# A change to a kernel

A Trainium2 kernel in raw Bass. Each change is traced through the code before it is run; then its result is given, and at the end why.

## The inputs

From the reference program:

~~~python
D_MODEL = 1024
BATCH = 1
SEQ = 512
DEPTH = 2
NORM_EPS = 1e-6
D_FF = 2816
D_MIX = D_MODEL
MLA_HEADS = 8
MLA_NOPE_DIM = 64
MLA_ROPE_DIM = 32
MLA_V_DIM = 64
MLA_QK_DIM = MLA_NOPE_DIM + MLA_ROPE_DIM
MLA_Q_RANK = 256
MLA_KV_RANK = 128
MLA_WIDTH = MLA_HEADS * MLA_V_DIM
ROPE_THETA = 10000.0
Q_BLOCK = 128
CONV_WIDTH = D_MIX // 4
CONV_KERNEL = 31
HY_WIDTH = D_MIX - MLA_WIDTH - CONV_WIDTH
HY_ORDER = 2
HY_SHORT_KERNEL = 3
HY_EMB_DIM = 33
HY_FILTER_DIM = 64
HY_FAST_DECAY_PCT = 0.3
HY_SLOW_DECAY_PCT = 1.5
HY_DECAY_TARGET = 1e-2
HY_FILTER_OUT = HY_ORDER * 2 * HY_WIDTH
IN_MLA_Q = MLA_Q_RANK
IN_MLA_KV = MLA_KV_RANK
IN_MLA_KPE = MLA_ROPE_DIM
IN_CONV = 2 * CONV_WIDTH
IN_HY = (HY_ORDER + 1) * HY_WIDTH
OFF_Q = 0
OFF_KV = OFF_Q + IN_MLA_Q
OFF_KPE = OFF_KV + IN_MLA_KV
OFF_CONV = OFF_KPE + IN_MLA_KPE
OFF_HY = OFF_CONV + IN_CONV
IN_COLS = OFF_HY + IN_HY
DEPTH_2 = 1
MEM_LEN = 256
HEAD_DIM = 64
NSA_HEADS = 16
NSA_KV_GROUPS = 4
CMP_LEN = 32
CMP_STRIDE = 16
def setup_inputs(seed=0):
    out = dict(first_inputs(seed))
    for name, value in second_inputs(seed + 1).items():
        if name != "x":
            out[name + "_2"] = value
    return out
def setup_inputs(seed=0):
    import zlib
    import numpy as np
    out = dict(_drawn_inputs(seed))
    spreads = {}
    factors = {'conv_ln_b': 2.895,
     'hy_filt_freq': 5.54,
     'g_mix_2': 3.128,
     'cmp_pos_k_2': 64.0,
     'cmp_pos_v_2': 64.0,
     'b_rg_a_2': 33.855,
     'b_rg_i_2': 8.0,
     'g_mem_2': 8.0,
     'g_mlp_2': 10.204,
     'g_final_2': 8.065,
     'conv_b_2': 3.632}
    for name, (base, spread) in spreads.items():
        noise = np.random.default_rng([zlib.crc32(name.encode()), seed]).standard_normal(out[name].shape)
        drawn = base * np.exp(spread * noise) if base else spread * noise
        out[name] = __import__('jax').numpy.asarray(drawn.astype(out[name].dtype))
    for name, factor in factors.items():
        out[name] = (out[name] * factor).astype(out[name].dtype)
    return out
~~~

## The kernel

This version passes the check below. Parts that the changes do not touch are left out, as marked.

~~~python
import math
from contextlib import ExitStack
import numpy as np
import concourse.bass as bass
from concourse import mybir
F32 = mybir.dt.float32
F32R = mybir.dt.float32r
I32 = mybir.dt.int32
ALU = mybir.AluOpType
ACT = mybir.ActivationFunctionType
AX = mybir.AxisListType
P = 128
T = 512
TB = T // P
D = 1024
KC = D // P
F = 2816
PARTS = (12, 10)
DEPTH = 2
EPS = 1e-6
HEADS, NOPE, ROPE, VDIM = 8, 64, 32, 64
QK = NOPE + ROPE
QRANK, KVRANK = 256, 128
TAPS = 31
CONVC = 256
HYC = 256
HYF = 64
EMB = 33
MEM = 256
HEADS2, GROUPS = 16, 4
HD = 64
NCMP = (T - 32) // 16 + 1
CPAD = 32
XHEADS = 4
PARTS2 = (12, 12, 8)
RING = 4
SPLIT = 2
SLOT = 12 * P
MAGIC = 1.5 * 2.0 ** 23
TWO_PI = (6.28125, 1.93500518798828125e-3, 3.0199159819567e-7)
NEG = -1e30
FLOOR = -1e29
LAYER_COLS = [("g_ffn1", 8), ("g_mix", 8), ("g_q", 2), ("g_kv", 1), ("conv_w", 2 * TAPS), ("conv_b", 2),
              ("ln_g", 2), ("ln_b", 2), ("short_w", 18), ("short_b", 6), ("fb", 3), ("freq", 1),
              ("hy_d", 4), ("g_out", 8), ("g_ffn2", 8)]
LAST_COLS = [("g_final1", 8), ("g_mix2", 8), ("conv_w2", 32), ("conv_b2", 8), ("b_a", 8), ("b_i", 8),
             ("lam", 8), ("g_mem", 8), ("g_mlp", 8), ("g_final2", 8), ("pos_k", 16), ("pos_v", 16),
             ("eps", 1), ("npad", 4), ("padfloor", 4), ("invf", 1)]
def column_places():
    at, places = 0, {}
    for layer in range(DEPTH):
        for name, n in LAYER_COLS:
            places[name, layer] = at
            at += n
    for name, n in LAST_COLS:
        places[name] = at
        at += n
    return places, at
# ... lines 59 to 61 left out
    def add(k, n):
        out.append((k, first[k], n))
        first[k] += n
    def ffn(parts, per):
        for part in parts:
            add(8, per * part)
            add(part, 8)
    for _ in range(DEPTH):
# ... lines 70 to 81 left out
class Walk:
    def __init__(self):
        self.n = self.m = self.aux = self.sq = self.norm = self.full = self.split = 0
        self.tables = self.hid = self.rope = self.unit = self.part = self.item = self.vec = self.act = self.loads = self.sums = self.gate = 0
    def gemm(self):
        self.n += 1
        self.m += 1
        return self.n - 1, self.m - 1
    def small(self):
        self.aux += 1
        self.m += 1
        return self.aux - 1, self.m - 1
    def bank(self):
        self.m += 1
        return self.m - 1
def at_turn(base, per, i):
    return base if i is None else i * per + base
def build(nc, d):
    places, ncols = column_places()
    plan, _ = stream()
    ctx = ExitStack()
    with ctx:
        base0 = (nc.sbuf_base + 31) // 32 * 32
        def place(name, shape, dt, at):
            return nc.alloc_sbuf_tensor_at(name, shape, dt, offset=base0 + at)
        K1 = 1024
        KB2 = T * 4
        X_AT, U_AT, RING_AT = 0, 16 * K1, 48 * K1
        H_AT = 96 * K1
        TMP_AT = 144 * K1
        ROPE_AT = 166 * K1
        SMALL_AT = 170 * K1
# ... lines 114 to 137 left out
        R_AT = 175 * K1
        def mid(name, shape, at, dt=F32):
            return place(name, shape, dt, at)
# ... lines 141 to 146 left out
        PADW = T + TAPS - 1
# ... lines 148 to 162 left out
        idft = mid("idft", [P, 2, TB, T], U_AT)
        v_tok = mid("v_tok", [P, TB, HYC], U_AT + 16 * K1)
        y_spec = mid("y_spec", [P, TB, 2, HYC], U_AT + 20 * K1)
        prod = [mid(f"prod{i}", [P, 2, HYC], U_AT + (28 + 2 * i) * K1) for i in range(2)]
        qn, kvn = hm_q[:, 0:2, :], hm_q[:, 2:3, :]
        q_all = mid("q_all", [P, HEADS, T], H_AT + 6 * K1)
        k_all = mid("k_all", [P, HEADS, T], H_AT + 22 * K1)
        v_all = mid("v_all", [P, TB, T], H_AT + 38 * K1)
        kpe_r = mid("kpe_r", [P, T], H_AT + 46 * K1)
        w_qb = mid("w_qb", [P, 2, HEADS * QK], R_AT + 8 * K1)
        w_kvb = mid("w_kvb", [P, 2, T], R_AT + 16 * K1)
        pt = [mid(f"pt{i}", [P, 1, TB, P], U_AT + 2 * i * K1) for i in range(2)]
        y2 = mid("y2", [P, KC, T], R_AT)
        gm0 = mid("gm0", [P, KC, T], R_AT + 16 * K1)
        w_ra = mid("w_ra", [P, 2, KC, P], H_AT)
        xpad = [mid(f"xpad{i}", [P, T + 3], H_AT + 8 * K1 + i * 2080) for i in range(2)]
        xc = [mid(f"xc{i}", [P, T], H_AT + (13 + 2 * i) * K1) for i in range(2)]
        rs = mid("rs", [P, T], H_AT + 17 * K1)
        isg = mid("isg", [P, T], H_AT + 19 * K1)
        th = mid("th", [P, T], H_AT + 21 * K1)
        sqt = mid("sqt", [P, T], H_AT + 23 * K1)
        gel = mid("gel", [P, T], H_AT + 25 * K1)
        gm1 = mid("gm1", [P, T], H_AT + 27 * K1)
        rw = mid("rw", [P, T], H_AT + 29 * K1)
        ra = mid("ra", [P, T], H_AT + 31 * K1)
        ru = mid("ru", [P, T], H_AT + 33 * K1)
        rh = mid("rh", [P, T], H_AT + 35 * K1)
        lamt = mid("lamt", [P, 8, KC], H_AT + 37 * K1)
        mem_t = mid("mem_t", [P, KC, MEM], R_AT + 20 * K1)
        mem_hi = mid("mem_hi", [P, KC, MEM], H_AT + 8 * K1, F32R)
        mem_lo = mid("mem_lo", [P, KC, MEM], H_AT + 16 * K1, F32R)
        kx = mid("kx", [P, 2, MEM], H_AT + 24 * K1)
        vx = mid("vx", [P, 2, MEM], H_AT + 26 * K1)
        qx = mid("qx", [P, 2, T], H_AT + 28 * K1)
        ox = mid("ox", [P, 2, T], H_AT + 32 * K1)
        w_xo = mid("w_xo", [P, 2, D], H_AT + 36 * K1)
        gm2 = [mid(f"gm2{i}", [P, T], H_AT + (44 + 2 * i) * K1) for i in range(2)]
# ... lines 200 to 209 left out
        prob2 = [mid(f"prob2{i}", [P, 2, T], U_AT + 4 * i * K1) for i in range(4)]
        pt2 = [mid(f"pt2{i}", [P, 2, TB, P], H_AT + (40 + 4 * i) * K1) for i in range(2)]
        k_cmp = mid("k_cmp", [P, GROUPS, 2, CPAD], TMP_AT + 10 * KB2)
        v_cmp = mid("v_cmp", [2 * CPAD, GROUPS, 2, HD], TMP_AT + 2 * KB2)
        gates = mid("gates", [P, TB, 48], TMP_AT + 3 * KB2)
        cmask = mid("cmask", [P, TB, CPAD], TMP_AT + 3 * KB2 + 768)
        causal = mid("causal", [P, P], TMP_AT + 3 * KB2 + 1280)
        cos_c = mid("cos_c", [HD, 2, GROUPS * NCMP], TMP_AT + 8 * KB2 + 768)
        out_t = mid("out_t", [P, KC, T], H_AT)
        psum = ctx.enter_context(nc.psum_tensor("psum", [P, 8 * T], F32))
        banks = [psum[:, T * i:T * i + T] for i in range(8)]
        ring = banks[0:4]
        score = [psum[:, T * i:T * i + 2 * T].rearrange("p (b n) -> p b n", b=2) for i in (4, 2)]
        product = banks[0:2]
        turned = banks[6:8]
        def sem(name):
            return ctx.enter_context(nc.semaphore(name))
        w_loaded = [sem(f"w_loaded{i}") for i in range(RING)]
        w_hi_ready = sem("w_hi_ready")
        w_split = sem("w_split")
        gemm_done = sem("gemm_done")
        aux_done = sem("aux_done")
        taken = [sem(f"taken{i}") for i in range(4)]
        sq_ready = sem("sq_ready")
        sq_used = sem("sq_used")
        sum_done = sem("sum_done")
        rinv_ready = sem("rinv_ready")
        gate_ready = sem("gate_ready")
        hid_full = sem("hid_full")
        u_full = sem("u_full")
        u_hi_ready = sem("u_hi_ready")
# ... lines 241 to 243 left out
        dve_link = sem("dve_link")
        vec_ready = sem("vec_ready")
        act_ready = sem("act_ready")
# ... lines 247 to 262 left out
        block = ctx.enter_context(nc.Block())
        def col(name, layer, k, rows=P):
            c = places[(name, layer) if layer is not None else name] + k
            return cols[0:rows, c:c + 1]
        def wait_taken(eng, m, i=None):
            eng.wait_ge(taken[m % 4], at_turn(m // 4 + 1, 1, i))
        def weights(n, k):
            hi = w_hi[n % SPLIT][:, 0:k * P].rearrange("p (k n) -> p k n", n=P)
            lo = w_lo[n % SPLIT][:, 0:k * P].rearrange("p (k n) -> p k n", n=P)
            return hi, lo
        SINES = (5, 7, 9)
        ORDER = range(TB)
        KEEP = [full[0], full[1], full[2], sg[0]]
        def unit(**kw):
            kw["rows"] = slice(0, P) if kw["kind"] == "cmp" else \
                slice(HD * (kw["head"] % 2), HD * (kw["head"] % 2) + HD)
            kw["closes"] = kw["kind"] == "cmp" or kw["head"] % 2 == 1 and kw["i"] == ORDER[-1]
            kw["opens"] = kw["kind"] == "cmp" or kw["head"] % 2 == 0 and kw["i"] == ORDER[0]
            kw["chunks"] = [(t, 2 * CPAD) for t in range(TB)] if kw["kind"] == "cmp" else \
                [(c, P) for c in range(kw["n"] // P)]
            return kw
        def mla_units():
            return [unit(head=h, i=i, kind="plain", scale=QK ** -0.5, n=T, keep=KEEP, pt=pt,
                         qk=[(0, q_all[0:QK, h, P * i:P * i + P], k_all[0:QK, h, :])],
                         v=[[v_all[:, j, VDIM * h:VDIM * h + VDIM] for j in range(TB)]])
                    for h in range(HEADS) for i in ORDER]
        def cross_units():
            return [unit(head=h, i=i, kind="plain", scale=HD ** -0.5, n=MEM, keep=KEEP, pt=ptx,
                         qk=[(0, qx[HD * (h % 2):HD * (h % 2) + HD, h // 2, P * i:P * i + P],
                              kx[HD * (h % 2):HD * (h % 2) + HD, h // 2, :])],
                         v=[[vx[:, j, HD * h:HD * h + HD] for j in range(MEM // P)]])
                    for h in range(XHEADS) for i in ORDER]
# ... lines 295 to 317 left out
        def parts_of(units, s):
            return sum(len(u["v"]) for u in units[0:max(s, 0)])
        TURN, VALUES = 3, 4
# ... lines 321 to 328 left out
                def load(j, i=None):
                    slot = (n + j) % RING
                    if i is not None or n + j >= RING:
                        sp.wait_ge(w_split, at_turn(n + j - RING + 1, RING, i))
                    index = first + j if i is None else i * RING + (first + j)
                    block_ = src[bass.ds(index, 1)].rearrange("o p f -> (o p) f")
                    sp.dma_start(w_raw[slot][:, 0:k * P], block_).then_inc(w_loaded[slot], 16)
# ... lines 336 to 350 left out
        def _(pool):
            n = 0
            for k, first, count in plan:
                def split(j, i=None):
# ... lines 355 to 361 left out
                    if i is not None or m >= SPLIT:
                        pool.wait_ge(gemm_done, at_turn(m - SPLIT + 1, RING, i))
                        if i is not None:
                            pool.sem_inc(pool_tick, 1)
                    pool.tensor_scalar(hi, raw, 1.0, 1.0, ALU.mult, ALU.mult).then_inc(w_hi_ready, 1)
                    pool.wait_ge(w_hi_ready, at_turn(m + 1, RING, i))
                    pool.tensor_tensor(lo, raw, hi.bitcast(F32), ALU.subtract).then_inc(w_split, 1)
                if count % RING:
                    for j in range(count):
# ... lines 371 to 379 left out
        def _(pe):
            w = Walk()
            def open_bank(m, i=None):
                if i is not None or m >= 4:
                    pe.wait_ge(taken[m % 4], at_turn(m // 4, 1, i))
                return ring[m % 4]
            def multiply(n, out, k, rhs_hi, rhs_lo, i=None, ready=None, order=None):
                pe.wait_ge(w_split, at_turn(n + 1, RING, i))
                hi, lo = weights(n, k)
                for s, c in enumerate(order or range(k)):
                    if ready is not None:
                        ready(s)
                    pe.matmul(out, hi[:, c, :], rhs_hi(c), start=(s == 0), stop=False)
                    pe.matmul(out, hi[:, c, :], rhs_lo(c), start=False, stop=False)
                    mm = pe.matmul(out, lo[:, c, :], rhs_hi(c), start=False, stop=(s == k - 1))
                mm.then_inc(gemm_done, 1)
            def of_u(ready=None):
                n, m = w.gemm()
                multiply(n, open_bank(m)[:, :], KC, lambda c: u_hi[:, c, :], lambda c: u_lo[:, c, :],
                         ready=ready)
            def u_arrives(c):
                pe.wait_ge(u_ready, w.split - KC + c + 1)
            def norm(tiles, size=T, split=True):
                m = w.bank()
                out = open_bank(m)
                for c in range(tiles):
                    pe.wait_ge(sq_ready, w.sq + 1)
                    pe.matmul(out[:, 0:size], ones[:, :], sq[w.sq % 2][:, 0:size], start=(c == 0),
                              stop=(c == tiles - 1)).then_inc(sq_used, 1)
                    w.sq += 1
                w.full += tiles
                w.norm += 1
                if split:
                    w.split += tiles
            def norm_x(split=True):
                m = w.bank()
                out = open_bank(m)
                w.sq += KC
                pe.wait_ge(sq_used, w.sq)
                pe.matmul(out[:, :], ones[:, :], std[:, :], start=True, stop=True).then_inc(sum_done, 1)
                w.full += KC
                w.norm += 1
                if split:
                    w.split += KC
            def looped(count, body):
                for j in range(4):
                    body(j, None)
                with pe.Fori(1, count // 4) as i:
                    for j in range(4):
                        body(j, i)
                w.n += count
                w.m += count
            def ffn(parts, per):
                for p, part in enumerate(parts):
                    def up(j, i):
                        ready = u_arrives if i is None and j == 0 and p == 0 else None
                        multiply(w.n + j, open_bank(w.m + j, i)[:, :], KC, lambda c: u_hi[:, c, :],
                                 lambda c: u_lo[:, c, :], i, ready)
                    looped(per * part, up)
                    def down(j, i):
                        ready = (lambda c: pe.wait_ge(h_ready, w.hid + c + 1)) if i is None and j == 0 else None
                        multiply(w.n + j, open_bank(w.m + j, i)[:, :], part, lambda c: h_hi[:, c, :],
                                 lambda c: h_lo[:, c, :], i, ready)
# ... lines 443 to 498 left out
            def rope_product(raw, rows, cols_, m_raw):
                a, m = w.small()
                out = open_bank(m)
                if m_raw is not None:
                    wait_taken(pe, m_raw)
                pe.matmul(out[0:rows, 0:cols_], rot[0:rows, 0:rows], raw, start=True,
                          stop=True).then_inc(aux_done, 1)
                w.rope += 1
            def mixer(layer):
                norm_x()
                w.loads += 4
                for k in range(14):
                    of_u(u_arrives if k == 0 else None)
                    if k in SINES:
# ... lines 513 to 517 left out
                        else:
                            pe.wait_ge(act_ready, w.act + l)
                            lhs, rhs = f_w23[:, l - 1, :], f_h[(l - 1) % 2][:, :]
                        pe.matmul(open_bank(m)[0:HYF, :], lhs, rhs, start=True, stop=True).then_inc(aux_done, 1)
                w.act += 3
                w.vec += 3
                pe.wait_ge(act_ready, w.act)
                for t in range(TB):
                    for o in range(2):
                        a, m = w.small()
                        pe.matmul(open_bank(m)[:, :], f_h[0][:, P * t:P * t + P],
                                  f_w4[:, T * o:T * o + T], start=True, stop=True).then_inc(aux_done, 1)
                outs = [open_bank(w.bank()) for _ in range(2)]
                for t in range(TB):
# ... lines 532 to 567 left out
                for o in range(2):
                    v0 = w.vec
                    if o == 1:
                        pe.wait_ge(vec_ready, v0)
                    jobs = []
                    for t in range(TB):
# ... lines 574 to 594 left out
                    for c in range(2):
                        a, m = w.small()
                        out = open_bank(m)
                        for j in range(TB):
                            if c == 0:
                                pe.wait_ge(vec_ready, v0 + j + 1)
                            for part in range(2):
                                mm = pe.matmul(out[:, :], y_spec[:, j, part, P * c:P * c + P],
# ... lines 603 to 609 left out
                for t in range(TB):
                    a, m = w.small()
                    pe.matmul(open_bank(m)[:, :], kvn[:, 0, P * t:P * t + P], w_kvb[:, 1, :], start=True,
                              stop=True).then_inc(aux_done, 1)
                norm(2, split=False)
                for h in range(0, HEADS, 2):
                    a, m = w.small()
                    pe.matmul(open_bank(m)[:, :], w_kvb[:, 0, NOPE * h:NOPE * h + P], kvn[:, 0, :],
                              start=True, stop=True).then_inc(aux_done, 1)
                rope_product(hm_q[0:QK, 3, :], QK, T, None)
                prev = None
# ... lines 621 to 639 left out
                def project(j, i):
                    ready = u_arrives if i is None and j == 0 else None
                    multiply(w.n + j, open_bank(w.m + j, i)[:, :], KC, lambda c: u_hi[:, c, :],
                             lambda c: u_lo[:, c, :], i, ready, order=(4, 5, 6, 7, 0, 1, 2, 3))
# ... lines 644 to 650 left out
                ffn(PARTS, 2)
                if layer == 0:
                    w.vec += 2
                    w.act += 2
                mixer(layer)
                norm_x()
                ffn(PARTS, 2)
            norm_x(split=False)
            norm(KC)
            w.loads += 2
            w.vec += 1
            w.act += 2
            for t in range(KC):
                for k in range(3):
                    of_u(u_arrives if t == 0 and k == 0 else None)
                w.vec += 1
                if t == 0:
                    pe.wait_ge(small_in, 16 * w.loads)
                pe.wait_ge(vec_ready, w.vec)
                for k in range(2):
                    a, m = w.small()
                    pe.matmul(open_bank(m)[:, :], w_ra[:, k, t, :], xc[t % 2][:, :], start=True,
                              stop=True).then_inc(aux_done, 1)
                w.act += 2
                w.vec += 1
            w.loads += 1
            for k in range(2):
                of_u()
            norm(KC, size=MEM)
            for k in range(2):
                n, m = w.gemm()
                multiply(n, open_bank(m)[:, 0:MEM], KC, lambda c: mem_hi[:, c, :],
                         lambda c: mem_lo[:, c, :], ready=u_arrives if k == 0 else None)
            for k in range(2):
                n, m = w.gemm()
                out = open_bank(m)
                pe.wait_ge(w_split, n + 1)
                hi, lo = weights(n, KC)
                for tc in range(2):
                    for c in range(KC):
                        for q, (a_, b_) in enumerate(((mem_hi, hi), (mem_lo, hi), (mem_hi, lo))):
                            mm = pe.matmul(out[:, P * tc:P * tc + P], a_[:, c, P * tc:P * tc + P], b_[:, c, :],
                                           start=(c == 0 and q == 0), stop=(c == KC - 1 and q == 2),
                                           skip_group_check=True)
                mm.then_inc(gemm_done, 1)
            attention(cross_units())
            pe.wait_ge(small_in, 16 * w.loads)
# ... lines 698 to 774 left out
            def project2(j, i):
                ready = u_arrives if i is None and j == 0 else None
                multiply(w.n + j, open_bank(w.m + j, i)[:, :], KC, lambda c: u_hi[:, c, :],
                         lambda c: u_lo[:, c, :], i, ready)
# ... lines 779 to 783 left out
        def _(act):
            w = Walk()
            def done(n, i=None):
                act.wait_ge(gemm_done, at_turn(n + 1, 4, i))
            def take(dst, src, m, func=ACT.Copy, **kw):
                return act.activation(dst, src, func, **kw).then_inc(taken[m % 4], 1)
            def small_load(dst, src):
                act.dma_start(dst, src).then_inc(small_in, 16)
                w.loads += 1
            def to_high(dst):
                act.wait_ge(u_full, w.full + 1)
                act.activation(dst, full[w.split % 3][:, 0:dst.shape[-1]], ACT.Copy).then_inc(u_hi_ready, 1)
                w.full += 1
                w.split += 1
            def norm(srcs, dim, ready, highs=None, size=T, between=None):
# ... lines 799 to 814 left out
                else:
                    for dst in highs:
                        to_high(dst)
            def norm_x(ready, scaled_later=False, split=True, over_operands=False):
                for c in range(KC):
                    ready(c)
# ... lines 821 to 841 left out
            def high_tiles(a=0, b=KC):
                return [u_hi[:, c, :] for c in range(a, b)]
            def x_updated(c):
                wait_taken(act, w.m - KC + c)
            def looped(count, per, body):
                body(None)
                with act.Fori(1, count // per) as i:
                    body(i)
# ... lines 850 to 865 left out
                    def turn(i):
                        for c in range(4 // per):
                            chunk(i, c)
# ... lines 869 to 912 left out
            def small_done(a):
                act.wait_ge(aux_done, a + 1)
            def mixer(layer):
                norm_x(x_updated)
                if layer == 0:
                    act.wait_ge(vec_ready, w.vec + 1)
                    act.activation(sinq[0:QK, :], f_a[0:QK, :], ACT.Sin).then_inc(act_ready, 1)
                    act.wait_ge(vec_ready, w.vec + 2)
                    act.activation(cosq[0:QK, :], f_n[0:QK, :], ACT.Sin).then_inc(act_ready, 1)
                    w.vec += 2
                    w.act += 2
# ... lines 924 to 931 left out
                for k in range(14):
# ... lines 933 to 940 left out
                    if k in SINES:
                        l = SINES.index(k)
                        w.small()
                        act.wait_ge(vec_ready, w.vec + l + 1)
                        act.activation(f_h[l % 2][:, :], f_a[0:HYF, :], ACT.Sin).then_inc(act_ready, 1)
                w.vec += 3
                w.act += 3
# ... lines 948 to 964 left out
                for j in range(TB):
# ... lines 966 to 969 left out
                    elif j == 1:
                        norm([y_conv[:, t, :] for t in range(2)], CONVC,
                             lambda t: act.wait_ge(vec_ready, v0 + 1 + t))
                        w.full -= 2
                        for t in range(2):
                            act.wait_ge(vec_ready, v0 + 3 + t)
                            act.activation(y_conv[:, t, :], y_conv[:, t, :], ACT.Silu,
                                           bias=col("ln_b", layer, t)).then_inc(act_ready, 1)
                        w.act += 2
                    elif j == 2:
# ... lines 980 to 983 left out
                for o in range(2):
# ... lines 985 to 993 left out
                    if o == 0:
                        norm([y_conv[:, t, :] for t in range(2)], CONVC, lambda t: act.wait_ge(act_ready, w.act))
                    w.aux += 2
                    w.m += 2
# ... lines 998 to 1029 left out
                def convolutions_high():
                    act.wait_ge(u_full, w.full)
                    for c in range(4):
                        src = y_conv[:, c, :] if c < 2 else hy[:, 2 + c, :]
                        act.activation(u_hi[:, 4 + c, :], src, ACT.Copy).then_inc(u_hi_ready, 1)
                    w.split += 4
# ... lines 1036 to 1046 left out
                ffn(PARTS, 2)
                mixer(layer)
                norm_x(x_updated, scaled_later=True, over_operands=True)
                ffn(PARTS, 2)
            norm_x(x_updated, split=False)
            u0 = w.full
            norm([x[:, c, :] for c in range(KC)], D, lambda c: act.wait_ge(u_full, u0 - KC + c + 1), high_tiles())
            small_load(w_ra[:, :, :, :], d["w_ra"])
            small_load(mem_t[:, :, :], d["mem_t"])
            act.activation(lamt[:, 0, :], cols[:, places["lam"]:places["lam"] + KC], ACT.Abs)\
               .then_inc(act_ready, 1)
            act.wait_ge(act_ready, w.act + 1)
            act.activation(lamt[:, 1, :], lamt[:, 0, :], ACT.Exp, scale=-1.0).then_inc(act_ready, 1)
            w.act += 2
            w.vec += 1
            for t in range(KC):
                n, m = w.gemm()
                done(n)
                if t >= 2:
                    act.wait_ge(vec_ready, w.vec - 3)
                take(xpad[t % 2][:, 3:T + 3], ring[m % 4][:, :], m)
                n, m = w.gemm()
                done(n)
                act.wait_ge(vec_ready, w.vec)
                take(gel[:, :], ring[m % 4][:, :], m, ACT.Gelu_apprx_tanh)
                n, m = w.gemm()
                done(n)
                take(gm1[:, :], ring[m % 4][:, :], m, ACT.Sigmoid)
                w.vec += 1
                for k, (dst, b) in enumerate(((rs, "b_a"), (isg, "b_i"))):
                    a, m = w.small()
                    small_done(a)
                    take(dst[:, :], ring[m % 4][:, :], m, ACT.Sigmoid, bias=col(b, None, t))
                    if k == 0:
                        m_r = m
                wait_taken(act, m_r)
                act.activation(th[:, :], rs[:, :], ACT.Tanh, scale=lamt[:, 7, t:t + 1]).then_inc(act_ready, 1)
                act.wait_ge(act_ready, w.act + 1)
                act.activation(sqt[:, :], th[:, :], ACT.Sqrt).then_inc(act_ready, 1)
                w.act += 2
                w.vec += 1
            act.wait_ge(vec_ready, w.vec)
            act.wait_ge(small_in, 16 * w.loads)
            small_load(w_xo[:, :, :], d["w_xo"])
            for k in range(2):
                n, m = w.gemm()
                done(n)
                take(qx[:, k, :], ring[m % 4][:, :], m)
            norm([mem_t[:, c, :] for c in range(KC)], D, lambda c: None, [mem_hi[:, c, :] for c in range(KC)],
                 size=MEM)
            for k in range(2):
                n, m = w.gemm()
                done(n)
                take(kx[:, k, :], ring[m % 4][:, 0:MEM], m)
            for k in range(2):
                n, m = w.gemm()
# ... lines 1103 to 1182 left out
            for c in range(KC):
                act.activation(u_hi[:, c, :], y2[:, c, :], ACT.Copy).then_inc(u_hi_ready, 1)
            w.split += KC
            w.n += 8
# ... lines 1187 to 1191 left out
        def _(dve):
            w = Walk()
            links = [0]
            def step(ins):
                links[0] += 1
                ins.then_inc(dve_link, 1)
                return links[0]
            def link(ins):
                dve.wait_ge(dve_link, step(ins))
            def done(n, i=None):
                dve.wait_ge(gemm_done, at_turn(n + 1, 4, i))
            def small_done(a):
                dve.wait_ge(aux_done, a + 1)
            def arrived(ins):
                w.vec += 1
                return ins.then_inc(vec_ready, 1)
            def norm(srcs, gains, outs=None, lows=None, highs=None, size=T, signal=None, gathered=False):
                m = w.bank()
# ... lines 1210 to 1220 left out
                for c in range(count + 1):
# ... lines 1222 to 1230 left out
                    if c >= 1 and outs is None:
                        dve.wait_ge(u_hi_ready, w.split + c)
                        dve.tensor_tensor(lows[c - 1], full[(w.split + c - 1) % 3][:, 0:size],
                                          highs[c - 1].bitcast(F32), ALU.subtract).then_inc(u_ready, 1)
                w.full += count
                if outs is None:
                    w.split += count
            def x_tiles():
                return [x[:, c, :] for c in range(KC)]
            def norm_x(name, layer, gathered=True):
                norm(x_tiles(), lambda c: col(name, layer, c), lows=[u_lo[:, c, :] for c in range(KC)],
                     highs=[u_hi[:, c, :] for c in range(KC)], gathered=gathered)
            def pass_over_x(scale, gains=None, over_operands=False):
                def scaled(c):
                    if w.split + c >= 3:
                        dve.wait_ge(u_ready, w.split + c - 2)
                    if w.hid:
                        dve.wait_ge(hid_full, w.hid)
                    dve.tensor_scalar(full[(w.split + c) % 3][:, :], x[:, c, :], gains(c), None,
                                      ALU.mult).then_inc(u_full, 1)
                def low(c):
                    dve.wait_ge(u_hi_ready, w.split + c + 1)
                    dve.tensor_tensor(u_lo[:, c, :], full[(w.split + c) % 3][:, :],
                                      u_hi[:, c, :].bitcast(F32), ALU.subtract).then_inc(u_ready, 1)
# ... lines 1255 to 1294 left out
            def looped(turns, body):
                body(None)
                with dve.Fori(1, turns) as i:
                    body(i)
            def add_to_x(scale):
                def turn(i):
                    for j in range(4):
                        m = w.m + j
                        tile = x[:, j, :] if i is None else \
                            x[:, bass.ds(i * 4 + j, 1), :].rearrange("p o t -> p (o t)")
                        done(w.n + j, i)
                        dve.scalar_tensor_tensor(tile, ring[m % 4][:, :], scale, tile, ALU.mult,
                                                 ALU.add).then_inc(taken[m % 4], 1)
                looped(2, turn)
                w.n += 8
                w.m += 8
# ... lines 1311 to 1341 left out
                    def turn(i):
                        for c in range(4 // per):
                            chunk(i, c)
# ... lines 1345 to 1357 left out
            def reduce_angle(a, n):
                link(dve.tensor_scalar(n, a, 1.0 / (2.0 * math.pi), MAGIC, ALU.mult, ALU.add))
                link(dve.tensor_scalar(n, n, MAGIC, None, ALU.subtract))
                for part in TWO_PI:
                    link(dve.scalar_tensor_tensor(a, n, -part, a, ALU.mult, ALU.add))
            def clamp_angle(a):
                return dve.tensor_scalar(a, a, 3.1415925, -3.1415925, ALU.min, ALU.max)
# ... lines 1365 to 1454 left out
            def mixer(layer):
                def c(name, k, rows=P):
                    return col(name, layer, k, rows)
# ... lines 1458 to 1528 left out
                for t in range(TB):
                    for o in range(2):
                        a, m = w.small()
                        small_done(a)
                        dve.tensor_tensor(filt[:, o, t, :, :].rearrange("p b c -> p (b c)"), ring[m % 4][:, :],
                                          decay[:, t, :], ALU.mult).then_inc(taken[m % 4], 1)
                    for m_ in (m - 1, m):
                        wait_taken(dve, m_)
# ... lines 1537 to 1546 left out
                for o, m in enumerate(sums_at):
                    dve.reciprocal(rk[:, o, :], ring[m % 4][:, 0:HYC]).then_inc(taken[m % 4], 1)
                for m in sums_at:
                    wait_taken(dve, m)
                for j in range(TB):
                    for part in range(2):
# ... lines 1553 to 1555 left out
                        if part == 0:
                            step(dve.tensor_tensor(spec[:, :, j, 2, :], src, rk, ALU.mult))
                        dve.tensor_tensor(spec[:, :, j, part, :], src, rk, ALU.mult).then_inc(taken[m % 4], 1)
                    m_spec = m
                    if j == 0:
# ... lines 1561 to 1589 left out
                for o in range(2):
                    w.aux += TB
                    w.m += TB
                    for j in range(TB):
# ... lines 1594 to 1599 left out
                        dve.tensor_tensor(prod[1][:, :, :], src, spec[:, o, j, 1:3, :], ALU.mult)\
                           .then_inc(taken[m % 4], 1)
                        dve.wait_ge(dve_link, links[0])
                        step(dve.tensor_tensor(y_spec[:, j, 0, :], prod[0][:, 0, :], prod[0][:, 1, :],
# ... lines 1604 to 1612 left out
                    for ch in range(2):
# ... lines 1614 to 1616 left out
                        dve.scalar_tensor_tensor(tmp, hy[:, 2 * o + ch, :], c("hy_d", 2 * o + ch),
                                                 ring[m % 4][:, :], ALU.mult, ALU.add).then_inc(taken[m % 4], 1)
                        wait_taken(dve, m)
                        arrived(dve.tensor_tensor(hy[:, 2 * o + 2 + ch, :], tmp, hy[:, 2 * o + 2 + ch, :],
# ... lines 1621 to 1643 left out
                for k in range(4):
                    src = y_conv[:, k, :] if k < 2 else hy[:, 2 + k, :]
                    dve.wait_ge(u_hi_ready, w.split + 1)
                    dve.tensor_tensor(u_lo[:, 4 + k, :], src, u_hi[:, 4 + k, :].bitcast(F32),
                                      ALU.subtract).then_inc(u_ready, 1)
                    w.split += 1
                norm([y_mla[:, k, :] for k in range(4)], lambda k: c("g_out", k),
# ... lines 1651 to 1663 left out
            w.act += 2
            dve.wait_ge(act_ready, w.act)
            lam = cols[:, places["lam"]:places["lam"] + KC]
            e, s, t_, z, p = (lamt[:, k, :] for k in (1, 2, 3, 4, 5))
            link(dve.tensor_scalar(t_, e, 2.0, None, ALU.add))
            link(dve.reciprocal(t_, t_))
            link(dve.tensor_tensor(s, e, t_, ALU.mult))
            link(dve.tensor_tensor(z, s, s, ALU.mult))
            link(dve.tensor_scalar(p, z, 1.0 / 17, 1.0 / 15, ALU.mult, ALU.add))
            for k in (13, 11, 9, 7, 5, 3, 1):
                link(dve.tensor_tensor(p, p, z, ALU.mult))
                link(dve.tensor_scalar(p, p, 1.0 / k, None, ALU.add))
            link(dve.tensor_tensor(p, p, s, ALU.mult))
            link(dve.tensor_scalar(t_, lam, -1.0, 0.0, ALU.mult, ALU.max))
            link(dve.scalar_tensor_tensor(t_, p, 2.0, t_, ALU.mult, ALU.add))
            link(dve.tensor_scalar(lamt[:, 7, :], t_, 4.0, None, ALU.mult))
            for k in range(2):
                link(dve.memset(xpad[k][:, 0:3], 0.0))
            w.vec += 1
            dve.sem_inc(vec_ready, 1)
            for t in range(KC):
                n, m = w.gemm()
                wait_taken(dve, m)
                src, acc = xpad[t % 2], xc[t % 2]
                link(dve.tensor_scalar(acc[:, :], src[:, 0:T], col("conv_w2", None, 4 * t),
                                       col("conv_b2", None, t), ALU.mult, ALU.add))
                for k in range(1, 4):
                    ins = dve.scalar_tensor_tensor(acc[:, :], src[:, k:k + T], col("conv_w2", None, 4 * t + k),
                                                   acc[:, :], ALU.mult, ALU.add)
                    if k < 3:
                        link(ins)
                    else:
                        arrived(ins)
                w.gemm()
                _, m_g = w.gemm()
                w.small()
                a, m_i = w.small()
                dve.wait_ge(act_ready, w.act + 1)
                link(dve.tensor_scalar(rw[:, :], th[:, :], 1.0, None, ALU.add))
                link(dve.reciprocal(rw[:, :], rw[:, :]))
                link(dve.tensor_scalar(ra[:, :], th[:, :], -1.0, 1.0, ALU.mult, ALU.add))
                link(dve.tensor_tensor(ra[:, :], ra[:, :], rw[:, :], ALU.mult))
                dve.wait_ge(act_ready, w.act + 2)
                link(dve.scalar_tensor_tensor(ru[:, :], sqt[:, :], 2.0, rw[:, :], ALU.mult, ALU.mult))
                wait_taken(dve, m_i)
                link(dve.tensor_tensor(ru[:, :], ru[:, :], isg[:, :], ALU.mult))
                link(dve.tensor_tensor(ru[:, :], ru[:, :], acc[:, :], ALU.mult))
                link(dve.tensor_tensor_scan(rh[:, :], ra[:, :], ru[:, :], 0.0, ALU.mult, ALU.add))
                link(dve.tensor_tensor(rh[:, :], rh[:, :], gel[:, :], ALU.mult))
                wait_taken(dve, m_g)
                arrived(dve.tensor_tensor(y2[:, t, :], rh[:, :], gm1[:, :], ALU.mult))
                w.act += 2
            dve.wait_ge(small_in, 16 * w.loads)
            w.loads += 1
            w.n += 2
            w.m += 2
            norm([mem_t[:, k, :] for k in range(KC)], lambda k: col("g_mem", None, k),
                 lows=[mem_lo[:, k, :] for k in range(KC)], highs=[mem_hi[:, k, :] for k in range(KC)], size=MEM)
            w.n += 4
            w.m += 4
            attention(cross_units(), lambda tile, src: dve.tensor_copy(ox[:, tile, :], src))
            for t in range(KC):
                _, m_g = w.gemm()
                a, m = w.small()
                wait_taken(dve, m_g)
                small_done(a)
                dve.tensor_tensor(sq[t % 2][:, :], ring[m % 4][:, :], gm2[t % 2][:, :], ALU.mult)\
                   .then_inc(taken[m % 4], 1)
                wait_taken(dve, m)
                arrived(dve.tensor_tensor(y2[:, t, :], y2[:, t, :], sq[t % 2][:, :], ALU.add))
# ... lines 1734 to 1780 left out
            def merge(tile, src):
                link(dve.tensor_tensor(sq[0][:, :], src, gm0[:, tile, :], ALU.mult))
                return dve.tensor_tensor(y2[:, tile, :], y2[:, tile, :], sq[0][:, :], ALU.add)
# ... lines 1784 to 1786 left out
            for c in range(KC):
                dve.wait_ge(u_hi_ready, w.split + 1)
                dve.tensor_tensor(u_lo[:, c, :], y2[:, c, :], u_hi[:, c, :].bitcast(F32),
                                  ALU.subtract).then_inc(u_ready, 1)
                w.split += 1
            pass_over_x(1.0, lambda k: col("g_mlp", None, k), over_operands=True)
# ... lines 1793 to 1796 left out
def _blocks(w, k):
    n = w.shape[1] // P
    return w.reshape(k, P, n, P).transpose(2, 1, 0, 3).reshape(n, P, k * P)
def _rows(v):
    return np.ascontiguousarray(v).reshape(-1, P).T
def _pad_rows(v):
    out = np.zeros((P, v.shape[1]), np.float32)
    out[:v.shape[0]] = v
    return out
def shape_constants():
# ... lines 1807 to 1821 left out
    def tables(pos, rows):
        ang = (inv2[:, None] * pos[None, :].astype(f)).astype(f).astype(np.float64)
        c = np.ones((HD, len(pos)))
        s = np.zeros((HD, len(pos)))
        c[0:16] = np.tile(np.cos(ang), (2, 1))
        s[0:16] = np.tile(np.sin(ang), (2, 1))
        return np.tile(c, (rows // HD, 1)).astype(f), np.tile(s, (rows // HD, 1)).astype(f)
    k["cos2"], k["sin2"] = tables(np.arange(T), P)
    cc, sc = tables(np.arange(NCMP) * 16 + 31, HD)
    k["cos_c"] = np.stack([np.tile(cc, (1, GROUPS)), np.tile(sc, (1, GROUPS))], 1)
# ... lines 1832 to 1853 left out
def layout(a):
    k = shape_constants()
    w = {8: [], 10: [], 12: []}
    def ffn(i, name):
        gate, up, down = (a[f"{name}_w_{x}"][i] for x in ("gate", "up", "down"))
        first = 0
        for part in PARTS:
            c = slice(P * first, P * (first + part))
            pair = np.stack([_blocks(gate[:, c], KC), _blocks(up[:, c], KC)], 1)
            w[8].append(pair.reshape(2 * part, P, D))
            w[part].append(_blocks(down[c], part))
            first += part
# ... lines 1866 to 1910 left out
    invf[NOPE:QK, 0] = np.tile(inv, 2)
# ... lines 1912 to 1925 left out
    ra = np.zeros((P, 2, KC, P), f)
# ... lines 1927 to 1937 left out
def kernel(**inputs):
    import concourse.bacc as bacc
    from concourse.bass_utils import run_bass_kernel_spmd
    arrays = layout({n: np.asarray(v) for n, v in inputs.items()})
    nc = bacc.Bacc("TRN2", target_bir_lowering=False, num_devices=1)
    d = {n: nc.dram_tensor(f"in_{n}", v.shape, mybir.dt.from_np(v.dtype), kind="ExternalInput").ap()
         for n, v in arrays.items()}
    d["out"] = nc.dram_tensor("out", (P, KC, T), F32, kind="ExternalOutput").ap()
    build(nc, d)
    r = run_bass_kernel_spmd(nc, [{f"in_{n}": v for n, v in arrays.items()}], core_ids=[0])
    y = r.results[0]["out"]
    return np.ascontiguousarray(y.transpose(2, 1, 0)).reshape(1, T, D)
~~~

## The check

Each version is built for the chip and then run in the instruction-level simulator with its race detector on. The run must end, and the outputs must be finite and agree with the reference within bounds. A version can fail by a data race, a semaphore race, a deadlock, NaN or inf, wrong values, a read of memory that it has not written, or a refusal by the build. The simulator fills memory that was never written with NaN and refuses most reads of bytes that still belong to an earlier tile.

## Change 1, to the kernel above

~~~diff
--- before.py
+++ after.py
@@ -175,13 +175,8 @@
         y2 = mid("y2", [P, KC, T], R_AT)
         gm0 = mid("gm0", [P, KC, T], R_AT + 16 * K1)
         w_ra = mid("w_ra", [P, 2, KC, P], H_AT)
-        xpad = [mid(f"xpad{i}", [P, T + 3], H_AT + 8 * K1 + i * 2080) for i in range(2)]
         xc = [mid(f"xc{i}", [P, T], H_AT + (13 + 2 * i) * K1) for i in range(2)]
         rs = mid("rs", [P, T], H_AT + 17 * K1)
-        isg = mid("isg", [P, T], H_AT + 19 * K1)
-        th = mid("th", [P, T], H_AT + 21 * K1)
-        sqt = mid("sqt", [P, T], H_AT + 23 * K1)
-        gel = mid("gel", [P, T], H_AT + 25 * K1)
         gm1 = mid("gm1", [P, T], H_AT + 27 * K1)
         rw = mid("rw", [P, T], H_AT + 29 * K1)
         ra = mid("ra", [P, T], H_AT + 31 * K1)
@@ -222,6 +217,7 @@
         score = [psum[:, T * i:T * i + 2 * T].rearrange("p (b n) -> p b n", b=2) for i in (4, 2)]
         product = banks[0:2]
         turned = banks[6:8]
+        gg, isg, th, sqt = banks[4:8]
         def sem(name):
             return ctx.enter_context(nc.semaphore(name))
         w_loaded = [sem(f"w_loaded{i}") for i in range(RING)]
@@ -663,16 +659,15 @@
             for t in range(KC):
                 for k in range(3):
                     of_u(u_arrives if t == 0 and k == 0 else None)
-                w.vec += 1
                 if t == 0:
                     pe.wait_ge(small_in, 16 * w.loads)
-                pe.wait_ge(vec_ready, w.vec)
+                wait_taken(pe, w.m - 3)
                 for k in range(2):
                     a, m = w.small()
                     pe.matmul(open_bank(m)[:, :], w_ra[:, k, t, :], xc[t % 2][:, :], start=True,
                               stop=True).then_inc(aux_done, 1)
-                w.act += 2
-                w.vec += 1
+            w.act += 2 * KC
+            w.vec += KC
             w.loads += 1
             for k in range(2):
                 of_u()
@@ -1059,20 +1054,17 @@
             act.activation(lamt[:, 1, :], lamt[:, 0, :], ACT.Exp, scale=-1.0).then_inc(act_ready, 1)
             w.act += 2
             w.vec += 1
+            v0 = w.vec
             for t in range(KC):
+                w.gemm()
                 n, m = w.gemm()
                 done(n)
-                if t >= 2:
-                    act.wait_ge(vec_ready, w.vec - 3)
-                take(xpad[t % 2][:, 3:T + 3], ring[m % 4][:, :], m)
-                n, m = w.gemm()
-                done(n)
-                act.wait_ge(vec_ready, w.vec)
-                take(gel[:, :], ring[m % 4][:, :], m, ACT.Gelu_apprx_tanh)
+                if t >= 1:
+                    act.wait_ge(vec_ready, v0 + t)
+                take(gg[:, :], ring[m % 4][:, :], m, ACT.Gelu_apprx_tanh)
                 n, m = w.gemm()
                 done(n)
                 take(gm1[:, :], ring[m % 4][:, :], m, ACT.Sigmoid)
-                w.vec += 1
                 for k, (dst, b) in enumerate(((rs, "b_a"), (isg, "b_i"))):
                     a, m = w.small()
                     small_done(a)
@@ -1084,7 +1076,7 @@
                 act.wait_ge(act_ready, w.act + 1)
                 act.activation(sqt[:, :], th[:, :], ACT.Sqrt).then_inc(act_ready, 1)
                 w.act += 2
-                w.vec += 1
+            w.vec += KC
             act.wait_ge(vec_ready, w.vec)
             act.wait_ge(small_in, 16 * w.loads)
             small_load(w_xo[:, :, :], d["w_xo"])
@@ -1677,42 +1669,41 @@
             link(dve.tensor_scalar(t_, lam, -1.0, 0.0, ALU.mult, ALU.max))
             link(dve.scalar_tensor_tensor(t_, p, 2.0, t_, ALU.mult, ALU.add))
             link(dve.tensor_scalar(lamt[:, 7, :], t_, 4.0, None, ALU.mult))
-            for k in range(2):
-                link(dve.memset(xpad[k][:, 0:3], 0.0))
             w.vec += 1
             dve.sem_inc(vec_ready, 1)
+            n0, m0, v0 = w.n, w.m, w.vec
+            def causal_conv(t):
+                m = m0 + 5 * t
+                dve.wait_ge(gemm_done, n0 + 3 * t + 1)
+                src, acc = ring[m % 4], xc[t % 2]
+                link(dve.tensor_scalar(acc[:, :], src[:, :], col("conv_w2", None, 4 * t + 3),
+                                       col("conv_b2", None, t), ALU.mult, ALU.add))
+                for k in (2, 1):
+                    link(dve.scalar_tensor_tensor(acc[:, 3 - k:T], src[:, 0:T - 3 + k], col("conv_w2", None, 4 * t + k),
+                                                  acc[:, 3 - k:T], ALU.mult, ALU.add))
+                dve.scalar_tensor_tensor(acc[:, 3:T], src[:, 0:T - 3], col("conv_w2", None, 4 * t),
+                                         acc[:, 3:T], ALU.mult, ALU.add).then_inc(taken[m % 4], 1)
+            causal_conv(0)
             for t in range(KC):
-                n, m = w.gemm()
-                wait_taken(dve, m)
-                src, acc = xpad[t % 2], xc[t % 2]
-                link(dve.tensor_scalar(acc[:, :], src[:, 0:T], col("conv_w2", None, 4 * t),
-                                       col("conv_b2", None, t), ALU.mult, ALU.add))
-                for k in range(1, 4):
-                    ins = dve.scalar_tensor_tensor(acc[:, :], src[:, k:k + T], col("conv_w2", None, 4 * t + k),
-                                                   acc[:, :], ALU.mult, ALU.add)
-                    if k < 3:
-                        link(ins)
-                    else:
-                        arrived(ins)
-                w.gemm()
-                _, m_g = w.gemm()
-                w.small()
-                a, m_i = w.small()
-                dve.wait_ge(act_ready, w.act + 1)
+                m_i = m0 + 5 * t + 4
+                if t < KC - 1:
+                    causal_conv(t + 1)
+                wait_taken(dve, m_i - 3)
+                wait_taken(dve, m_i - 2)
+                step(dve.tensor_tensor(gg[:, :], gg[:, :], gm1[:, :], ALU.mult))
+                dve.wait_ge(act_ready, w.act + 2)
                 link(dve.tensor_scalar(rw[:, :], th[:, :], 1.0, None, ALU.add))
                 link(dve.reciprocal(rw[:, :], rw[:, :]))
-                link(dve.tensor_scalar(ra[:, :], th[:, :], -1.0, 1.0, ALU.mult, ALU.add))
-                link(dve.tensor_tensor(ra[:, :], ra[:, :], rw[:, :], ALU.mult))
-                dve.wait_ge(act_ready, w.act + 2)
+                step(dve.scalar_tensor_tensor(ra[:, :], th[:, :], 1.0, rw[:, :], ALU.subtract, ALU.mult,
+                                              reverse0=True))
+                wait_taken(dve, m_i)
+                step(dve.tensor_tensor(isg[:, :], isg[:, :], xc[t % 2][:, :], ALU.mult))
                 link(dve.scalar_tensor_tensor(ru[:, :], sqt[:, :], 2.0, rw[:, :], ALU.mult, ALU.mult))
-                wait_taken(dve, m_i)
-                link(dve.tensor_tensor(ru[:, :], ru[:, :], isg[:, :], ALU.mult))
-                link(dve.tensor_tensor(ru[:, :], ru[:, :], acc[:, :], ALU.mult))
-                link(dve.tensor_tensor_scan(rh[:, :], ra[:, :], ru[:, :], 0.0, ALU.mult, ALU.add))
-                link(dve.tensor_tensor(rh[:, :], rh[:, :], gel[:, :], ALU.mult))
-                wait_taken(dve, m_g)
-                arrived(dve.tensor_tensor(y2[:, t, :], rh[:, :], gm1[:, :], ALU.mult))
+                link(dve.tensor_tensor(isg[:, :], ru[:, :], isg[:, :], ALU.mult))
+                link(dve.tensor_tensor_scan(rh[:, :], ra[:, :], isg[:, :], 0.0, ALU.mult, ALU.add))
+                arrived(dve.tensor_tensor(y2[:, t, :], rh[:, :], gg[:, :], ALU.mult))
                 w.act += 2
+            w.n, w.m, w.aux = n0 + 3 * KC, m0 + 5 * KC, w.aux + 2 * KC
             dve.wait_ge(small_in, 16 * w.loads)
             w.loads += 1
             w.n += 2
~~~

### Trace

1. The diff, hunk by hunk.
- Hunk 1 drops the SBUF tensors `xpad`, `isg`, `th`, `sqt`, `gel`.
- Hunk 2 names PSUM banks: `gg`=4, `isg`=5, `th`=6, `sqt`=7.
- Hunk 3 (PE) replaces the `vec_ready` wait by `wait_taken(pe, w.m - 3)`; `w.vec` gains KC instead of 2·KC.
- Hunks 4 and 5 (ACT) drop the `xpad` copy and its wait, send Gelu to `gg`, and wait `vec_ready >= v0 + t`.
- Hunk 6 (DVE) adds `causal_conv` reading ring bank `m % 4`, run one tile ahead, rewrites the gate chain, and sets `w.n, w.m, w.aux` by hand.

2. Operand legality. The Trainium skill, PSUM — Partial Sum Buffer, allows VectorE at most one tensor input from PSUM, and VectorE and ScalarE writes of 4-byte types. Each DVE instruction has at most one: `src` with `acc` (SBUF), `gg` with `gm1`, `th` with `rw`, `isg` with `xc`, `sqt` with `rw`, `ru` with `isg`, the scan's `ra` with `isg`, `rh` with `gg`. All are F32 on 128 partitions. ACT writes fp32 into PSUM. On `reverse0=True` the Trainium skill does not say; by its name it gives `(1 - th) * rw`, the old `ra`.

3. Convolution values. Old: `xpad[j + 3] = src[j]`, so tap k reads `src[j + k - 3]`, zero for negative indices. New: tap 3 with bias on all 512 columns; k=2 writes `acc[:, 1:512]` from `src[:, 0:511]`; k=1 `acc[:, 2:512]` from `src[:, 0:510]`; tap 0 `acc[:, 3:512]` from `src[:, 0:509]`. Same shifts, and the first instruction writes all of `acc`. The product `ru * isg * xc` and `rh * gel * gm1` are only regrouped.

4. Counts. `vec_ready`: one `sem_inc`, then eight `arrived`, so PE, ACT and DVE all gain 1+8. After `arrived` of tile t the value is v0+t+1, so ACT's `v0 + t` means tile t-1 is finished. `taken`: banks m0+5t+{0..4} each get one increment, the first now from DVE's last tap. `w.n` gains 24, `w.m` 40, `w.aux` 16, as in the old loop. On PE, `w.m - 3` after three gemms is m0+5t, the convolution's bank.

5. Deadlock? Write G0, G1, G2 for gemms at m0+5t+0..2, S0, S1 for m0+5t+3, +4. `open_bank(m)` waits for the take of m-4. G0(t+1) needs Gelu(t); G1(t+1) needs `gm1`(t); G2(t+1) needs `rs`(t); S0(t+1) needs `isg`(t) and conv(t+1); S1(t+1) needs conv(t+1). DVE trip t begins with conv(t+1), needing G0(t+1), hence S1(t) issued and Gelu(t), which needs `arrived`(t-1), earlier on DVE. Trip 0: conv(0), conv(1) need G0(0), Gelu(0) (no wait at t=0), S0(0), S1(0) (need conv(0)). Trip 7 has no lookahead. No cycle forms.

6. Ring bank of G0. DVE reads after `gemm_done >= n0 + 3t + 1`; the next writer S1(t), at m+4, waits on the last tap's `taken`. The three earlier taps are each `link`ed before it. Closed.

7. `xc[t % 2]`. conv(t+1) overwrites the buffer of tile t-1. PE's readers S0, S1(t-1) finished before ACT's `small_done` and the `isg` take, which DVE waited for with `wait_taken(dve, m_i)` in trip t-1. DVE's own reader, the `step` on `isg * xc`, is covered by the following `link`, which waits for the cumulative `dve_link` count. The read of `xc[t]` in trip t follows the unlinked last tap: `wait_taken(dve, m_i)` means ACT took S1(t), and PE issued S1(t) after `wait_taken(pe, w.m - 3)`. Ordered through the chain.

8. Bank 4, `gg`. ACT writes Gelu(t) after `vec_ready >= v0 + t`, which follows the last read of `gg` in tile t-1. DVE multiplies after `wait_taken(dve, m_i - 3)` and `m_i - 2`, the takes of G1 and G2. The `step` is covered by the next `link` before the final read. `gm1`(t+1) follows the wait `v0 + t + 1` on ACT's queue, so DVE's read is complete.

9. Banks 5, 6, 7. `isg`(t): DVE waits `wait_taken(dve, m_i)`, and meanwhile ACT works on banks 6 and 7 or has finished. DVE first touches `th` after `act_ready >= w.act + 2`, when both Tanh and the Sqrt that reads bank 6 and writes bank 7 are complete, so ACT and DVE never share bank 6. ACT's next writes to 5, 6, 7 come behind the `v0 + t + 1` wait. The `step` on `ra` reads `rw` after its `link`; `ru`'s `link` covers the steps on `ra` and `isg` before `ru * isg` and the scan. `ru` and `ra` are independent.

10. Removed waits. The old ACT loop ran `act.wait_ge(vec_ready, w.vec)` at t=0, the value raised after `lamt[:, 7, :]` was written. The new loop skips it at t=0. Is Tanh(0)'s read of `lamt[:, 7, 0:1]` still ordered? DVE `link`s that write, then runs conv(0), whose last tap raises `taken[m0 % 4]`; PE waits for it before S0(0); ACT waits `small_done` for S0(0) before `rs` and Tanh. The chain holds for the data.

11. Semaphore race on `vec_ready`? `dve.sem_inc` takes it to v0 and nobody waits at v0 any more; all increments come from DVE, and `sem_inc` follows a `link` wait. A wait at v0+1 needs both `sem_inc` and `arrived`(0), which lies many waits later. Whether earlier `vec_ready` increments complete before the `sem_inc` is unchanged. On `taken[k]`, successive increments alternate between DVE and ACT, but each is behind PE's `open_bank` wait for the previous one, and each waiter: DVE's wait for Gelu(t) precedes the next increment on that slot, `rs`(t+1)... the index m0+5t+1+4 is G0(t+1), so that increment is conv(t+1)'s.

12. Resolving step 11. In trip t, conv(t+1) raises `taken[(m0+5t+5) % 4]`, the slot of m_i-3, before `wait_taken(dve, m_i - 3)`. The increments remain ordered: conv(t+1) waits for G0(t+1), opened after Gelu(t)'s take. The threshold is therefore first reached only by Gelu(t)'s increment, and the wait is redundant. The old PE-side pattern of late waits is not relied on; the ordering chain closes it. `wait_taken(dve, m_i - 2)` likewise: the next increment, Gelu(t+1), is behind `arrived`(t).

13. Other users of banks 4 to 7 are `score` and `turned`, inside `attention`, which is left out. Before: the last attention lies ahead of `ffn` and the norms, whose PE work precedes `done(n)` for Gelu(0). After: cross attention on PE follows gemms whose banks ACT releases after `act.wait_ge(vec_ready, w.vec)`; `norm` and the `kx` gemms reuse those banks (qx takes at m, m+1; reopened at m+4, m+5), so PE is behind DVE's last read. The matmul flags there are not printed.

14. Weighing. No certain fault was found. The riskiest access is DVE's read of bank 6 beside ACT's Sqrt, closed by `dve.wait_ge(act_ready, w.act + 2)`; next is Tanh(0)'s read of `lamt`, closed through `wait_taken(pe, w.m - 3)`. Residual risks are a build refusal of `reverse0` and an unseen use of banks 4 to 7. The version is expected to pass.

Verdict before the run: it passes the check (chance of passing: 77 in 100).

### Result

The version passed the check. It also gave the right result on a Trainium2 chip.

## Why change 1 passed

A near version failed with a data race:

~~~text
PsumBankConflict: PSUM bank conflict (core 0): DVE READ(psum) and the earlier Activation READ(psum) both use PSUM bank 6, partitions 0-31, and nothing orders them: the earlier instruction is Activation instruction #612 and engine DVE is only synchronized with Activation instructions through #611.
Prior Instruction I-17087 : ACT Activation wait:S[act_ready]>=15 out=[dt.float32@psum_set+3584:[[4096, 128], [1, 512]]] in=[dt.float32@psum_set+3072:[[4096, 128], [1, 512]], 0, 1, 0] func=ActivationFunctionType.Sqrt  update:S[act_ready]++1
[cut]
~~~

From that version to this one:

~~~diff
--- before.py
+++ after.py
@@ -1692,5 +1692,5 @@
                 wait_taken(dve, m_i - 2)
                 step(dve.tensor_tensor(gg[:, :], gg[:, :], gm1[:, :], ALU.mult))
-                dve.wait_ge(act_ready, w.act + 1)
+                dve.wait_ge(act_ready, w.act + 2)
                 link(dve.tensor_scalar(rw[:, :], th[:, :], 1.0, None, ALU.add))
                 link(dve.reciprocal(rw[:, :], rw[:, :]))
@@ -1699,5 +1699,4 @@
                 wait_taken(dve, m_i)
                 step(dve.tensor_tensor(isg[:, :], isg[:, :], xc[t % 2][:, :], ALU.mult))
-                dve.wait_ge(act_ready, w.act + 2)
                 link(dve.scalar_tensor_tensor(ru[:, :], sqt[:, :], 2.0, rw[:, :], ALU.mult, ALU.mult))
                 link(dve.tensor_tensor(isg[:, :], ru[:, :], isg[:, :], ALU.mult))
~~~

The change moves `th` into PSUM bank 6 (`gg, isg, th, sqt = banks[4:8]`). Two engines read it there: ACT in `act.activation(sqt[:, :], th[:, :], ACT.Sqrt)` and DVE in `rw = th + 1` and the `ra` instruction. In SBUF, DVE could start after Tanh. In PSUM it cannot. The Trainium skill, PSUM — Partial Sum Buffer, states that two engines on one bank and quadrant at once collide, reads against reads included.

The line that keeps this right is `dve.wait_ge(act_ready, w.act + 2)`, now placed before DVE's first read of `th`. Tanh raises `act_ready` to `w.act + 1`, and Sqrt raises it to `w.act + 2`.

The near version waited `w.act + 1` at that point and `w.act + 2` only before `ru`. Its message names the Sqrt, I-17087, which reads `psum_set+3072` (6 × 512, bank 6) and writes `+3584` (bank 7). DVE was synchronized through #611, the Tanh that the Sqrt itself waits for with `act_ready>=15`, but not through #612. The DVE read is likely `dve.tensor_scalar(rw[:, :], th[:, :], 1.0, ...)`. The skill page says such colliding readers mostly get wrong data on trn2; the near version on a chip is not run.

The trace in hindsight. Step 9 decided it: DVE first touches `th` after `act_ready >= w.act + 2`, once the Sqrt has finished reading bank 6. Step 14 named this as the riskiest access.

Step 12 is right about "the next increment, Gelu(t+1)". The slot of `m_i - 2` = m0+5t+2 is next raised at m0+5t+6 = m0+5(t+1)+1. That is G1(t+1), the Gelu take, so it stands. The reason step 12 gives for calling `wait_taken(dve, m_i - 3)` redundant holds for trips 0 to 6 only, since trip 7 runs no `causal_conv(t + 1)`.

Step 11 has two false details. Increments on one `taken` slot do not alternate between DVE and ACT: in this loop one in five comes from DVE's last tap and four come from ACT's takes. The increment after Gelu(t)'s is conv(t+1)'s, not `rs`(t+1)'s, and it is issued before DVE's wait, as the end of step 11 and step 12 correct.

Step 13 names the wrong reusers. The `qx` gemms hold m and m+1, `norm` opens m+2, the `kx` gemms open m+3 and m+4, and the two gemms after them open m+5 and m+6. The `qx` banks are reopened by the second `kx` gemm and by the gemm that follows it, not by `norm`. The ordering that the step concludes still holds.

The result settles the doubts on `reverse0=True`, a guess from its name in step 2, and on other users of banks 4 to 7. Step 13 rested on left-out lines of `attention` and `norm`.

To carry over. When a tensor moves from SBUF into a PSUM bank, list every TensorE, ScalarE and VectorE access to that bank, reads included. Check that each wait covers the other engine's last access to the bank, not only the instruction that produced the data.
